# A change to a kernel

A Trainium2 kernel in Tile for eight cores. Each change is traced through the code before it is run; then its result is given, and at the end why.

## The reference

~~~python
import jax, jax.numpy as jnp
from jax import lax
import numpy as np
D_MODEL = 1024
BATCH = 1
SEQ = 2048
DEPTH = 1
CHUNK = 64
N_LEFT_CHUNKS = 8
A_HEADS = 8
A_HEAD_DIM = 64
A_WIDTH = A_HEADS * A_HEAD_DIM
REL_CLIP = 128
R_HEADS = 8
R_KEY_DIM = 64
R_VAL_DIM = 128
R_QK_WIDTH = R_HEADS * R_KEY_DIM
R_V_WIDTH = R_HEADS * R_VAL_DIM
ROPE_BASE = 10000.0
NORM_EPS = 1e-6
GN_EPS = 1e-5
NEG_INF = -1e30
IN_SPLITS = (A_WIDTH, A_WIDTH, A_WIDTH, A_WIDTH, R_QK_WIDTH, R_QK_WIDTH, R_V_WIDTH, R_V_WIDTH, D_MODEL, D_MODEL)
IN_WIDTH = 4 * A_WIDTH + 2 * R_QK_WIDTH + 2 * R_V_WIDTH + 2 * D_MODEL
kernel_name = "hybrid_chunk_attn_retention_gated"
def rms_norm(x, gain):
    xf = x.astype(jnp.float32)
    y = xf * lax.rsqrt(jnp.mean(xf * xf, axis=-1, keepdims=True) + NORM_EPS)
    return (y * gain.astype(jnp.float32)).astype(x.dtype)
def split_columns(proj):
    outs = []
    start = 0
    for width in IN_SPLITS:
        outs.append(proj[..., start:start + width])
        start += width
    return outs
def rotary(x, positions):
    half = x.shape[-1] // 2
    inv_freq = jnp.power(ROPE_BASE, -jnp.arange(half, dtype=jnp.float32) / half)
    ang = positions.astype(jnp.float32)[:, None] * inv_freq[None, :]
    cos = jnp.cos(ang)[None, :, None, :]
    sin = jnp.sin(ang)[None, :, None, :]
    x1 = x[..., :half].astype(jnp.float32)
    x2 = x[..., half:].astype(jnp.float32)
    out = jnp.concatenate([x1 * cos - x2 * sin, x1 * sin + x2 * cos], axis=-1)
    return out.astype(x.dtype)
def chunk_band_attention(q, k, v, rel_bias):
    B, S, H, d = q.shape
    n_chunks = S // CHUNK
    band = (N_LEFT_CHUNKS + 1) * CHUNK
    q_local = jnp.arange(CHUNK)
    p = jnp.arange(band)
    dist = q_local[:, None] + N_LEFT_CHUNKS * CHUNK - p[None, :]
    idx = jnp.clip(dist, -REL_CLIP, REL_CLIP) + REL_CLIP
    bias = rel_bias[:, idx].astype(jnp.float32)
    valid = (jnp.arange(n_chunks)[:, None] - N_LEFT_CHUNKS + p[None, :] // CHUNK) >= 0
    scale = d ** -0.5
    def one_sequence(args):
        qb, kb, vb = args
        qc = qb.reshape(n_chunks, CHUNK, H, d)
        pad = jnp.zeros((N_LEFT_CHUNKS, CHUNK, H, d), kb.dtype)
        kp = jnp.concatenate([pad, kb.reshape(n_chunks, CHUNK, H, d)], axis=0)
        vp = jnp.concatenate([pad, vb.reshape(n_chunks, CHUNK, H, d)], axis=0)
        k_band = jnp.concatenate([kp[i:i + n_chunks] for i in range(N_LEFT_CHUNKS + 1)], axis=1)
        v_band = jnp.concatenate([vp[i:i + n_chunks] for i in range(N_LEFT_CHUNKS + 1)], axis=1)
        s = jnp.einsum('nqhd,nkhd->nhqk', qc, k_band).astype(jnp.float32) * scale + bias[None]
        s = jnp.where(valid[:, None, None, :], s, NEG_INF)
        w = jax.nn.softmax(s, axis=-1).astype(vb.dtype)
        o = jnp.einsum('nhqk,nkhd->nqhd', w, v_band)
        return o.reshape(S, H, d)
    return lax.map(one_sequence, (q, k, v))
def retention_chunkwise(q, k, v, gn_gain):
    B, S, H, dk = q.shape
    dv = v.shape[-1]
    n_chunks = S // CHUNK
    log_gamma = jnp.log1p(-jnp.exp2(-5.0 - jnp.arange(H, dtype=jnp.float32)))
    j = jnp.arange(CHUNK, dtype=jnp.float32)
    intra_decay = jnp.exp(jnp.abs(j[:, None] - j[None, :])[None] * log_gamma[:, None, None])
    cross_decay = jnp.exp((j + 1.0)[None, :] * log_gamma[:, None])
    state_decay = jnp.exp((CHUNK - 1.0 - j)[None, :] * log_gamma[:, None])
    chunk_decay = jnp.exp(CHUNK * log_gamma)
    qc = q.reshape(B, n_chunks, CHUNK, H, dk) * (dk ** -0.5)
    kc = k.reshape(B, n_chunks, CHUNK, H, dk)
    vc = v.reshape(B, n_chunks, CHUNK, H, dv)
    s = jnp.einsum('bnqhd,bnkhd->bnhqk', qc, kc) * intra_decay
    o_intra = jnp.einsum('bnhqk,bnkhe->bnqhe', s, vc)
    kv = jnp.einsum('bnkhd,hk,bnkhe->nbhde', kc, state_decay, vc).astype(jnp.float32)
    def step(state, kv_n):
        return state * chunk_decay[None, :, None, None] + kv_n, state
    _, state_prev = lax.scan(step, jnp.zeros((B, H, dk, dv), jnp.float32), kv)
    o_cross = jnp.einsum('bnqhd,nbhde->bnqhe', qc, state_prev) * cross_decay.T[:, :, None]
    o = (o_intra + o_cross).astype(jnp.float32).reshape(B, S, H, dv)
    mean = jnp.mean(o, axis=-1, keepdims=True)
    var = jnp.mean(jnp.square(o - mean), axis=-1, keepdims=True)
    o = (o - mean) * lax.rsqrt(var + GN_EPS)
    o = o.reshape(B, S, H * dv) * gn_gain.astype(jnp.float32)
    return o.astype(v.dtype)
def setup_float32(seed: int = 0) -> dict:
    key = jax.random.key(0)
    ks = jax.random.split(key, 10)
    x = jax.random.normal(ks[0], (BATCH, SEQ, D_MODEL), jnp.float32)
    norm_gain = 1.0 + 0.01 * jax.random.normal(ks[1], (DEPTH, D_MODEL), jnp.float32)
    w_in = jax.random.normal(ks[2], (DEPTH, D_MODEL, IN_WIDTH), jnp.float32) * D_MODEL ** -0.5
    rel_bias = 0.5 * jax.random.normal(ks[3], (DEPTH, A_HEADS, 2 * REL_CLIP + 1), jnp.float32)
    gn_gain = 1.0 + 0.01 * jax.random.normal(ks[4], (DEPTH, R_V_WIDTH), jnp.float32)
    w_out_attn = jax.random.normal(ks[5], (DEPTH, A_WIDTH, D_MODEL), jnp.float32) * A_WIDTH ** -0.5
    w_out_ret = jax.random.normal(ks[6], (DEPTH, R_V_WIDTH, D_MODEL), jnp.float32) * R_V_WIDTH ** -0.5
    w_out = jax.random.normal(ks[7], (DEPTH, D_MODEL, D_MODEL), jnp.float32) * D_MODEL ** -0.5
    final_gain = 1.0 + 0.01 * jax.random.normal(ks[8], (D_MODEL,), jnp.float32)
    return {"x": x, "norm_gain": norm_gain, "w_in": w_in, "rel_bias": rel_bias,
            "gn_gain": gn_gain, "w_out_attn": w_out_attn, "w_out_ret": w_out_ret,
            "w_out": w_out, "final_gain": final_gain}
def reference_float32(x, norm_gain, w_in, rel_bias, gn_gain, w_out_attn, w_out_ret, w_out, final_gain):
    B, S, _ = x.shape
    positions = jnp.arange(S)
    for l in range(DEPTH):
        h = rms_norm(x, norm_gain[l])
        proj = jnp.einsum('bsd,df->bsf', h, w_in[l])
        q_a, k_a, v_a, g_a, q_r, k_r, v_r, g_r, m_a, m_r = split_columns(proj)
        o_a = chunk_band_attention(q_a.reshape(B, S, A_HEADS, A_HEAD_DIM),
                                   k_a.reshape(B, S, A_HEADS, A_HEAD_DIM),
                                   v_a.reshape(B, S, A_HEADS, A_HEAD_DIM),
                                   rel_bias[l]).reshape(B, S, A_WIDTH)
        branch_a = jnp.einsum('bsf,fd->bsd', o_a * jax.nn.silu(g_a), w_out_attn[l])
        qr = rotary(q_r.reshape(B, S, R_HEADS, R_KEY_DIM), positions)
        kr = rotary(k_r.reshape(B, S, R_HEADS, R_KEY_DIM), positions)
        o_r = retention_chunkwise(qr, kr, v_r.reshape(B, S, R_HEADS, R_VAL_DIM), gn_gain[l])
        branch_r = jnp.einsum('bsf,fd->bsd', o_r * jax.nn.silu(g_r), w_out_ret[l])
        mixed = jax.nn.sigmoid(m_a) * branch_a + jax.nn.sigmoid(m_r) * branch_r
        x = x + jnp.einsum('bsd,de->bse', mixed, w_out[l]).astype(x.dtype)
    return rms_norm(x, final_gain)
_drawn_inputs = setup_float32
def setup_float32(seed=0):
    import zlib
    import numpy as np
    out = dict(_drawn_inputs(seed))
    spreads = {}
    factors = {'norm_gain': 7.951, 'rel_bias': 5.108, 'gn_gain': 8.0, 'final_gain': 5.996}
    for name, (base, spread) in spreads.items():
        noise = np.random.default_rng([zlib.crc32(name.encode()), seed]).standard_normal(out[name].shape)
        drawn = base * np.exp(spread * noise) if base else spread * noise
        out[name] = __import__('jax').numpy.asarray(drawn.astype(out[name].dtype))
    for name, factor in factors.items():
        out[name] = (out[name] * factor).astype(out[name].dtype)
    return out
def setup_inputs():
    return {k: jnp.asarray(v).astype(jnp.bfloat16) for k, v in setup_float32(0).items()}
def reference(**inputs):
    out = reference_float32(**{k: v.astype(jnp.float32) for k, v in inputs.items()})
    return jax.tree.map(lambda v: v.astype(jnp.bfloat16), out)
~~~

## The kernel

This version passes the check below. Parts that the changes do not touch are left out, as marked.

~~~python
from contextlib import ExitStack
import ml_dtypes
import numpy as np
import concourse.bass as bass
import concourse.tile as tile
from concourse import mybir
from concourse.libnrt import PhysicalAddress
from concourse.replica_groups import get_dma_mask_from_physical, logical_to_physical_core_id
F32 = mybir.dt.float32
BF16 = mybir.dt.bfloat16
F16 = mybir.dt.float16
I32 = mybir.dt.int32
AF = mybir.ActivationFunctionType
ALU = mybir.AluOpType
AX = mybir.AxisListType
ENG = mybir.EngineType
BIG = 60000.0
GROUPS = [list(range(8))]
def input_shard_spec():
    return {"x": (None, ("core_a", "core_b", "hbm"), None)}
def _tables():
    h = np.arange(8, dtype=np.float64)
# ... lines 23 to 51 left out
        for half in range(2):
# ... lines 53 to 58 left out
    for r in range(8):
        for s in range(min(r, 7)):
            sw[r, :, s, :] = g128 ** (2 * (r - 1 - s))
    rep = lambda a: np.broadcast_to(a.reshape(1, 128, -1), (8, 128, a.size // 128))
    blobf = np.concatenate([rot, rep(kd), rep(g128), sw.reshape(8, 128, 28)], axis=2)
    eye = np.eye(128)
    blobh = np.concatenate([eye[::-1], 2 * eye, dmat.reshape(128, 1024), qd.reshape(128, 512)], axis=1)
    krows = np.broadcast_to(krows.reshape(8, 7, 3, 1, 256), (8, 7, 3, 8, 256)).reshape(8, 7, 6144)
    qrows = np.broadcast_to(qrows.reshape(7, 1, 256), (7, 8, 256)).reshape(7, 2048)
    return dict(
        krows=krows.astype(np.float16), qrows=qrows.astype(np.float16),
        blobf=np.ascontiguousarray(blobf.astype(np.float32)),
        blobh=blobh.astype(np.float16), ident=eye.astype(np.float16),
    )
def _peer(arm, rank):
    base = arm.logical - arm.logical % 8
    node = int(arm) // 128
    phys = logical_to_physical_core_id(base + rank, node % 4, trn_type="TRN2")
    return phys
def kernel(tc: tile.TileContext, ins: dict, outs: list) -> None:
    nc = tc.nc
    T = {n: nc.inline_tensor(a, name="tab_" + n) for n, a in _tables().items()}
    x, w_in = ins["x"], ins["w_in"]
    out = outs[0]
    pid = nc.partition_id()
    def send_to(cc, arm, rank, dst, src, sem):
        phys = _peer(arm, rank)
        mask = get_dma_mask_from_physical(arm.pa.phys % 128, phys % 128)
        pa = PhysicalAddress.from_phys(phys)
        cc.remote_dma(dst, src, remote_sem=sem, pid=pa.pnc, routing_id=arm.pa.rid, dma_engine_mask=mask)
        return bin(mask).count("1")
    def send_16(cc, arm, rank, dst, src, sem):
        mask = get_dma_mask_from_physical(arm.pa.phys % 128, _peer(arm, rank) % 128)
        if bin(mask).count("1") == 16:
            return send_to(cc, arm, rank, dst, src, sem)
        n = src.shape[-1] // 2
        return send_to(cc, arm, rank, dst[:, :n], src[:, :n], sem) + send_to(cc, arm, rank, dst[:, n:], src[:, n:], sem)
    with ExitStack() as es:
        P = lambda n, b=1: es.enter_context(tc.tile_pool(name=n, bufs=b))
        const = P("const")
        wring = P("wring", 8)
        main = P("main")
        work = P("work", 2)
        one = P("one", 1)
        psA = es.enter_context(tc.psum_pool(name="psA", bufs=2))
        psT = es.enter_context(tc.psum_pool(name="psT", bufs=1))
        psS = es.enter_context(tc.psum_pool(name="psS", bufs=1))
        psP = es.enter_context(tc.psum_pool(name="psP", bufs=2))
        psO = es.enter_context(tc.psum_pool(name="psO", bufs=1))
        dram = es.enter_context(tc.tile_pool(name="dram", bufs=1, space=bass.MemoryType.DRAM))
        es.enter_context(tc.manual_schedule(engines={ENG.PE, ENG.SP}))
        pace = dram.tile([32, 2], BF16, name="pace")
        loaded = []
        def new_w(shape=(128, 8, 512), name="w"):
            if len(loaded) >= 2:
                n = len(loaded)
                nc.sync.dma_start(out=pace[n:n + 1, :], in_=loaded[n - 2])
            t = wring.tile(list(shape), BF16, name=name, tag="w")
            loaded.append(t[127:128, shape[1] - 1, shape[2] - 2:shape[2]])
            return t
        wz = work.tile([128, 512], F16, name="wz", tag="pP")
        nc.vector.memset(wz[:], 0.0)
        wps = psA.tile([128, 512], F32, name="wps", tag="mm")
        for _ in range(14):
            nc.tensor.matmul(wps[:], lhsT=wz[:, 0:128], rhs=wz[:], start=True, stop=True)
        def load_w(src, kt):
            t = new_w()
            nc.sync.dma_start(out=t[:, :kt, :], in_=src)
            return t
        def win(c0):
            return w_in[0, :, c0:c0 + 512].rearrange("(kt p) c -> p kt c", p=128)
        def load_win(c0):
            return load_w(win(c0), 8)
        xt = main.tile([128, 2, 1024], BF16, name="xt")
        ident = const.tile([128, 128], F16, name="ident")
        gain8 = const.tile([16, 128], BF16, name="gain8")
        rel = const.tile([8, 257], BF16, name="rel")
        blobf = const.tile([128, 296], F32, name="blobf")
        blobh = const.tile([128, 1792], F16, name="blobh")
        Kaug = main.tile([71, 3, 8, 256], F16, name="Kaug")
        Qaug = main.tile([71, 8, 256], F16, name="Qaug")
        nc.sync.dma_start(out=xt[:, 0, :], in_=x[0, 0:128, :])
        nc.sync.dma_start(out=ident[:], in_=T["ident"][:, :])
        nc.sync.dma_start(out=xt[:, 1, :], in_=x[0, 128:256, :])
        nc.sync.dma_start(out=gain8[0:8, :], in_=ins["norm_gain"][0, :].rearrange("(kt p) -> kt p", p=128))
        nc.sync.dma_start(out=gain8[8:16, :], in_=ins["gn_gain"][0, :].rearrange("(kt p) -> kt p", p=128))
        wv = new_w()
        for hf in range(2):
            nc.sync.dma_start(out=wv[:, 4 * hf:4 * hf + 4, :], in_=win(1024)[:, 4 * hf:4 * hf + 4, :])
        nc.sync.dma_start(out=rel[:], in_=ins["rel_bias"][0, :, :])
        gain32 = const.tile([128, 16], F32, name="gain32")
        E = const.tile([8, 384], BF16, name="E")
        nc.gpsimd.tensor_copy(E[:, 0:256], rel[:, 1:257])
        nc.gpsimd.tensor_copy(E[:, 256:384], rel[:, 256:257].to_broadcast([8, 128]))
        Eh = const.tile([8, 128], F16, name="Eh")
        nc.gpsimd.tensor_copy(Eh[:], E[:, 256:384])
        pg = psP.tile([128, 16], F32, name="pgain", tag="st")
        nc.tensor.matmul(pg[:], lhsT=gain8[:], rhs=ident[0:16, 0:16], start=True, stop=True)
        nc.scalar.activation(gain32[:], pg[:], AF.Copy)
        wk = load_win(512)
        Ed = dram.tile([8, 384], BF16, name="Ed")
        nc.sync.dma_start(out=Ed[:], in_=E[:])
        Ehd = dram.tile([8, 128], F16, name="Ehd")
        nc.sync.dma_start(out=Ehd[:], in_=Eh[:])
        nc.sync.dma_start(out=Qaug[64:71, :, :].rearrange("p h q -> p (h q)"), in_=T["qrows"][:, :])
        nc.sync.dma_start(out=Kaug[64:71, :, :, :].rearrange("p s h k -> p (s h k)"), in_=T["krows"][bass.ds(pid, 1), :, :].rearrange("o p k -> p (o k)"))
        for b in range(2):
            nc.gpsimd.dma_start(out=Qaug[65 + b:66 + b, :, b * 128:(b + 1) * 128], in_=Ehd[:].unsqueeze(0))
        nc.sync.dma_start(out=blobf[:], in_=T["blobf"][bass.ds(pid, 1), :, :].rearrange("o p c -> p (o c)"))
        wkr = load_win(2560)
        BT = const.tile([128, 8, 256], BF16, name="BT")
        src = Ed[:, :]
        nc.sync.dma_start(out=BT[:], in_=bass.AP(src.tensor, src.offset, [[1, 128], [384, 8], [1, 256]]))
        wvr = [load_win(3072 + 512 * c) for c in range(2)]
        wq = load_win(0)
        wqr = load_win(2048)
        nc.sync.dma_start(out=blobh[:], in_=T["blobh"][:, :])
        rot = blobf[:, 0:256].rearrange("p (b c) -> p b c", b=2)
        kd = blobf[:, 256:264]
# ... lines 178 to 180 left out
        flip = blobh[:, 0:128]
        ident2 = blobh[:, 128:256]
        dmat = blobh[:, 256:1280].rearrange("p (h q) -> p h q", h=8)
        def rsqrt(dst, v, n):
            y = work.tile([128, 8], F32, name="rs_y")[:, :n]
            t = work.tile([128, 8], F32, name="rs_t")[:, :n]
            nc.vector.tensor_scalar(y.bitcast(I32), v.bitcast(I32), -0.5, float(0x5F3759DF), ALU.mult, ALU.add)
            for it in range(2):
                o = dst if it == 1 else y
                nc.vector.tensor_tensor(t, y, y, ALU.mult)
                nc.vector.scalar_tensor_tensor(t, t, -0.5, v, ALU.mult, ALU.mult)
                nc.vector.scalar_tensor_tensor(o, t, 1.5, y, ALU.add, ALU.mult)
        hTs = [main.tile([128, 4, 256], F16, name="hT%d" % i) for i in range(2)]
        def hT(kt, lo=0, hi=256):
            return hTs[kt // 4][:, kt % 4, lo:hi]
        rstd = const.tile([128, 2], F32, name="rstd")
        def norm(b):
            ss = work.tile([128, 2], F32, name="ss")
            junk = work.tile([128, 2, 512], BF16, name="junk", tag="pP")
            ms = work.tile([128, 1], F32, name="ms")
            if b == 0:
                nc.scalar.activation(junk[:, 0, :], xt[:, b, 0:512], AF.Square, accum_out=ss[:, 0:1])
                nc.vector.scalar_tensor_tensor(junk[:, 1, :], xt[:, b, 512:1024], 1.0, xt[:, b, 512:1024], ALU.mult, ALU.mult, accum_out=ss[:, 1:2])
                nc.vector.tensor_scalar(ms[:], ss[:, 1:2], 1.0 / 1024, 1e-6, ALU.mult, ALU.add)
                nc.vector.scalar_tensor_tensor(ms[:], ss[:, 0:1], 1.0 / 1024, ms[:], ALU.mult, ALU.add)
            else:
                nc.scalar.activation(junk[:], xt[:, b, :], AF.Square, accum_out=ss[:, 0:1])
                nc.vector.tensor_scalar(ms[:], ss[:, 0:1], 1.0 / 1024, 1e-6, ALU.mult, ALU.add)
            rsqrt(rstd[:, b:b + 1], ms[:], 1)
            hn = work.tile([128, 1024], F16, name="hn", tag="mixed", bufs=4)
            nc.vector.tensor_scalar(hn[:], xt[:, b, :], rstd[:, b:b + 1], None, ALU.mult)
            return hn
        def norm_T(b, hn):
            bs = slice(b * 128, (b + 1) * 128)
            for half in range(2):
                pool, tag = ((psT, "tr"), (psO, "o"))[half] if b == 0 else (psP, "st")
                pt = pool.tile([128, 4, 128], F16, name="pt", tag=tag)
# ... lines 218 to 229 left out
        Vwin = main.tile([128, 3, 2, 8, 64], F16, name="Vwin")
        def proj_tok(w, b):
            ps = psA.tile([128, 512], F32, name="psp", tag="mm")
            for kt in range(8):
                nc.tensor.matmul(ps[:], lhsT=hT(kt, b * 128, (b + 1) * 128), rhs=w[:, kt, :], start=(kt == 0), stop=(kt == 7))
            return ps
        def proj_feat(w, m2):
            ps = psA.tile([128, 2, 256], F32, name="psf", tag="mm")
            for i in range(2):
                m = 2 * m2 + i
                for kt in range(8):
                    nc.tensor.matmul(ps[:, i, :], lhsT=w[:, kt, m * 128:(m + 1) * 128], rhs=hT(kt), start=(kt == 0), stop=(kt == 7))
            return ps
# ... lines 243 to 247 left out
        for m2 in range(2):
# ... lines 249 to 252 left out
        with tc.collective(replica_groups=GROUPS, shared_outs=[Kaug[0:64, 0:2, :, :], Vwin[:, 0:2, :, :, :]], sems=1, alternate_barrier_sems=True) as cc:
            (rv,) = cc.sems
            for arm in tc.SwitchCoreId([ENG.Pool], n=256):
                r = arm.logical % 8
                inc = 0
                for t, flat in ((Vwin[:], "p b h d -> p (b h d)"), (Kaug[0:64, :, :, :], "p h k -> p (h k)")):
                    for d in (1, 2):
                        dst, src = t[:, 2 - d].rearrange(flat), t[:, 2].rearrange(flat)
                        inc += send_16(cc, arm, (r + d) % 8, dst, src, rv)
            cc.wait_inc(rv, inc, acquire=[Kaug[0:64, 0:2, :, :], Vwin[:, 0:2, :, :, :]])
        qk_tok = main.tile([128, 2, 2, 512], F16, name="qk_tok")
        def rope(ps, b, which):
            v = ps[:].rearrange("p (h d) -> p h d", h=8)
            t1 = work.tile([128, 8, 64], F32, name="t1", tag="t1")
            nc.vector.tensor_tensor(t1[:], v, rot[:, b, 0:64].unsqueeze(1).to_broadcast([128, 8, 64]), ALU.mult)
            t2 = work.tile([128, 8, 64], F32, name="t2", tag="t2")
            for hf in range(2):
                nc.vector.tensor_tensor(
                    t2[:, :, 32 * hf:32 * hf + 32], v[:, :, 32 - 32 * hf:64 - 32 * hf],
                    rot[:, b, 64 + 32 * hf:96 + 32 * hf].unsqueeze(1).to_broadcast([128, 8, 32]), ALU.mult)
            nc.gpsimd.tensor_tensor(
                qk_tok[:, b, which, :].rearrange("p (h d) -> p h d", h=8), t1[:], t2[:], ALU.add)
        for b in range(2):
            rope(proj_tok(wkr, b), b, 1)
        kw = main.tile([128, 2, 512], F16, name="kw")
# ... lines 278 to 282 left out
        vr = main.tile([128, 2, 1024], F16, name="vr")
# ... lines 284 to 287 left out
        KV0 = main.tile([128, 4, 128], F32, name="KV0")
        Csend = main.tile([128, 4, 128], BF16, name="Csend")
        gK = main.tile([128, 4, 128], F32, name="gK")
        def q_feat(m2):
            ps = proj_feat(wq, m2)
            for half in range(2):
                sl = slice(64 * half, 64 * half + 64)
                nc.scalar.activation(Qaug[0:64, 4 * m2 + half:4 * m2 + 4:2, :], ps[sl, :, :], AF.Copy, scale=0.125)
        q_feat(0)
        for b in range(2):
            for p2 in range(2):
                pool, tag = (psP, "st") if b == 0 else ((psT, "tr"), (psO, "o"))[p2]
                ps = pool.tile([128, 2, 256], F32, name="pskv", tag=tag)
# ... lines 301 to 313 left out
        Call_t = main.tile([128, 8, 512], BF16, name="Call", tag="ct")
        Call = Call_t[:]
        with tc.collective(replica_groups=GROUPS, shared_outs=[Call], sems=1) as cc:
            (rv,) = cc.sems
            inc = cc.remote_dma_broadcast_einops(Call, Csend[:].rearrange("p a e -> p (a e)"), remote_sem=rv, repeat="R p f -> S p R f")
            cc.wait_inc(rv, inc, acquire=[Call])
        q_feat(1)
        for b in range(2):
            rope(proj_tok(wqr, b), b, 0)
        ga = main.tile([128, 2, 512], F16, name="ga")
        gr = main.tile([128, 2, 1024], F16, name="gr")
        thms = {}
        def gate(ps, dst):
            th = work.tile([128, 512], F32, name="th", tag="th")
            nc.scalar.activation(th[:], ps[:], AF.Tanh, scale=0.5)
            nc.vector.scalar_tensor_tensor(dst, th[:], 1.0, ps[:], ALU.add, ALU.mult)
        def fillers():
            def steps(w, b, ps):
                for kt in range(8):
                    nc.tensor.matmul(ps[:], lhsT=hT(kt, b * 128, (b + 1) * 128), rhs=w[:, kt, :], start=(kt == 0), stop=(kt == 7))
                    yield
            for kind, col in (("ga", 1536), ("gr", 4096), ("gr", 4608)):
                w = load_win(col)
                for b in range(2):
                    ps = psA.tile([128, 512], F32, name="psp", tag="mm")
# ... lines 339 to 344 left out
            thm = thms[0] = main.tile([128, 2, 8, 256], BF16, name="thm", tag="ct")
            for c, which in ((0, 0), (0, 1), (1, 0), (1, 1)):
                w = load_win(5120 + 1024 * which + 512 * c)
                for m2 in range(2):
                    ps = psA.tile([128, 2, 256], F32, name="psf", tag="mm")
# ... lines 350 to 357 left out
        def fill(n):
            for _ in range(n):
                if next(fgen, "end") == "end":
                    return False
            return True
        go = [main.tile([128, 1536], F16, name="go%d" % b) for b in range(2)]
        recs, pPs, pTs = {}, {}, {}
        def at_S(b, h):
            sp = psS.tile([128, 1024], F32, name="sp", tag="s")
# ... lines 367 to 377 left out
            nm = work.tile([128, 1], F32, name="nm")
            nc.vector.tensor_reduce(nm[:], sp[:, 0:640], AX.X, ALU.max, negate=True)
            sm = work.tile([128, 1], F32, name="sme")
            pP = pPs[b, h] = work.tile([128, 640], F16, name="pP", tag="pP")
            nc.scalar.activation(pP[:], sp[:, 0:640], AF.Exp, bias=nm[:], accum_out=sm[:])
            rec = recs[b, h] = work.tile([128, 1], F32, name="rec", bufs=4)
            nc.vector.reciprocal(rec[:], sm[:])
        def at_T(b, h):
            tp = psP.tile([128, 5, 128], F16, name="tp", tag="st")
            for kb in range(5):
                nc.tensor.transpose(tp[:, kb, :], pPs[b, h][:, kb * 128:(kb + 1) * 128], ident[:])
            pT = pTs[b, h] = work.tile([128, 5, 128], F16, name="pT", tag="pT")
            if h % 2:
                nc.vector.tensor_copy(pT[:], tp[:])
            else:
                nc.scalar.activation(pT[:], tp[:], AF.Copy)
        def at_O(b, h):
            op = psO.tile([128, 64], F32, name="op", tag="o")
            for kb in range(5):
                nc.tensor.matmul(op[:], lhsT=pTs[b, h][:, kb, :], rhs=Vwin[:, (b + kb) // 2, (b + kb) % 2, h, :], start=(kb == 0), stop=(kb == 4))
            hs = slice(64 * h, 64 * h + 64)
            nc.vector.scalar_tensor_tensor(go[b][:, hs], op[:], recs[b, h][:], ga[:, b, hs], ALU.mult, ALU.mult)
        St = main.tile([128, 2, 4, 2, 128], BF16, name="St")
        qbd = main.tile([128, 2, 4, 2, 128], F16, name="qbd")
        nc.gpsimd.memset(St[:], 0.0)
        nc.gpsimd.memset(qbd[:], 0.0)
        acc = main.tile([128, 4, 128], F32, name="acc")
        for s in range(7):
            dst = acc if s == 0 else work.tile([128, 4, 128], F32, name="sacc", tag="t1")
# ... lines 407 to 409 left out
        for half in range(2):
            sl = slice(64 * half, 64 * half + 64)
            nc.gpsimd.tensor_copy(St[sl, 0, :, half, :], acc[sl, :, :])
            t = work.tile([128, 4, 128], F32, name="st1", tag="t1")
            nc.gpsimd.tensor_tensor(t[sl, :, :], acc[sl, :, :], g128[sl, :].unsqueeze(2).to_broadcast([64, 4, 128]), ALU.mult)
            nc.gpsimd.tensor_tensor(St[sl, 1, :, half, :], t[sl, :, :], KV0[sl, :, :], ALU.add)
        def retention(b):
            tq = psT.tile([128, 8, 128], F16, name="tq", tag="tr")
            for w in range(2):
                for pr in range(4):
                    nc.tensor.transpose(tq[:, 4 * w + pr, :], qk_tok[:, b, w, pr * 128:(pr + 1) * 128], ident[:])
            kT = work.tile([128, 4, 128], F16, name="kT")
            nc.scalar.activation(kT[:], tq[:, 4:8, :], AF.Copy)
            for half in range(2):
                sl = slice(64 * half, 64 * half + 64)
                nc.scalar.activation(qbd[sl, b, :, half, :], tq[sl, 0:4, :], AF.Copy)
            qwT = work.tile([128, 4, 128], F16, name="qwT")
            nc.vector.tensor_tensor(qwT[:], tq[:, 0:4, :], qd, ALU.mult)
            yield
            prs = []
            for hg in range(2):
                sp = psP.tile([128, 4, 128], F32, name="rs", tag="st")
                for i in range(2):
                    pr = 2 * hg + i
                    nc.tensor.matmul(sp[:, 2 * i:2 * i + 2, :], lhsT=kT[:, pr, :], rhs=qbd[:, b, pr, :, :], start=True, stop=True)
                pr_ = work.tile([128, 4, 128], F16, name="pr_")
                nc.vector.tensor_tensor(pr_[:], sp[:], dmat[:, 4 * hg:4 * hg + 4, :], ALU.mult)
                prs.append(pr_)
                yield
            for hg in range(2):
                op = psT.tile([128, 4, 128], F32, name="ro", tag="tr")
                for i in range(2):
                    pr = 2 * hg + i
                    nc.tensor.matmul(op[:, 2 * i:2 * i + 2, :], lhsT=qwT[:, pr, :], rhs=St[:, b, pr, :, :], start=(i == 0), stop=False, skip_group_check=True)
                for i in range(4):
                    h = 4 * hg + i
                    nc.tensor.matmul(op[:, i, :], lhsT=prs[hg][:, i, :], rhs=vr[:, b, h * 128:(h + 1) * 128], start=False, stop=True, skip_group_check=True)
                oc = work.tile([128, 4, 128], F32, name="oc", tag="t2")
                nc.scalar.activation(oc[:], op[:], AF.Copy)
                st6 = work.tile([128, 4, 6], F32, name="st6")
                mv = work.tile([128, 4, 2], F32, name="mv")
                for i in range(4):
                    nc.vector.bn_stats(st6[:, i, :], oc[:, i, :])
                for i in range(4):
                    nc.vector.bn_aggr(mv[:, i, :], st6[:, i, :])
                vv = work.tile([128, 4], F32, name="vv")
                nc.vector.tensor_scalar(vv[:], mv[:, :, 1], 4.0, 4e-5, ALU.mult, ALU.add)
                rs = work.tile([128, 4], F32, name="rsd")
                rsqrt(rs[:], vv[:], 4)
                nb = work.tile([128, 4], F32, name="nb")
                nc.vector.scalar_tensor_tensor(nb[:], mv[:, :, 0], -1.0, rs[:], ALU.mult, ALU.mult)
                orn = work.tile([128, 4, 128], F16, name="orn")
                for i in range(4):
                    nc.gpsimd.tensor_scalar(orn[:, i, :], oc[:, i, :], rs[:, i:i + 1], nb[:, i:i + 1], ALU.mult, ALU.add)
                nc.gpsimd.tensor_tensor(
                    go[b][:, 512 + 512 * hg:1024 + 512 * hg], orn[:].rearrange("p h e -> p (h e)"),
                    gr[:, b, 512 * hg:512 * hg + 512], ALU.mult)
                yield
        goT = [one.tile([128, 12, 128], F16, name="goT%d" % b) for b in range(2)]
        mT = [None, None]
        outw = {}
        def load_out():
            nc.sync.dma_start(out=fg[:], in_=ins["final_gain"][:].partition_broadcast(128))
            woa_t = new_w((128, 4, 1024), "woa")
            nc.sync.dma_start(out=woa_t[:], in_=ins["w_out_attn"][0, :, :].rearrange("(kt p) c -> p kt c", p=128))
            outw["a"] = [woa_t[:, :, c * 512:(c + 1) * 512] for c in range(2)]
            outw["r"] = [load_w(ins["w_out_ret"][0, :, c * 512:(c + 1) * 512].rearrange("(kt p) c -> p kt c", p=128), 8) for c in range(2)]
            outw["o"] = [load_w(ins["w_out"][0, :, c * 512:(c + 1) * 512].rearrange("(kt p) c -> p kt c", p=128), 8) for c in range(2)]
        fg = const.tile([128, 1024], BF16, name="fg")
        outr = out[0, :, :].rearrange("(r b p) d -> b p r d", r=8, b=2)
        def go_T(b, part):
            pool, tag = ((psO, "o"), (psT, "tr"), (psP, "st"))[part]
            pt = pool.tile([128, 4, 128], F16, name="pg", tag=tag)
            for i in range(4):
                f = 4 * part + i
                nc.tensor.transpose(pt[:, i, :], go[b][:, f * 128:(f + 1) * 128], ident[:])
            if part == 0:
                nc.vector.tensor_copy(goT[b][:, 0:4, :], pt[:])
            elif part == 1:
                nc.vector.tensor_tensor(goT[b][:, 4:8, :], pt[:], gain32[:, 8:12].unsqueeze(2).to_broadcast([128, 4, 128]), ALU.mult)
            else:
                for i in range(4):
                    nc.scalar.activation(goT[b][:, 8 + i, :], pt[:, i, :], AF.Copy, scale=gain32[:, 12 + i:13 + i])
        def branch(b, c):
            if c == 0:
                mT[b] = one.tile([128, 8, 128], F16, name="mT%d" % b)
            pa = psA.tile([128, 4, 128], F32, name="pa", tag="mm")
            pr = psA.tile([128, 4, 128], F32, name="prr", tag="mm")
            for ps, lo, n, w in ((pa, 0, 4, outw["a"][c]), (pr, 4, 8, outw["r"][c])):
                for f in range(4):
                    for kt in range(n):
                        nc.tensor.matmul(ps[:, f, :], lhsT=w[:, kt, f * 128:(f + 1) * 128], rhs=goT[b][:, lo + kt, :], start=(kt == 0), stop=(kt == n - 1))
            th = thms[0][:, :, 4 * c:4 * c + 4, b * 128:(b + 1) * 128]
            ta = one.tile([128, 4, 128], F16, name="ta")
            nc.vector.scalar_tensor_tensor(ta[:], th[:, 0], 1.0, pa[:], ALU.add, ALU.mult)
            tr = one.tile([128, 4, 128], F16, name="trr")
            nc.vector.scalar_tensor_tensor(tr[:], th[:, 1], 1.0, pr[:], ALU.add, ALU.mult)
            nc.vector.tensor_tensor(mT[b][:, 4 * c:4 * c + 4, :], ta[:], tr[:], ALU.add)
        yfs, s2s, pys = {}, {}, {}
        rfs = [const.tile([128, 1], F32, name="rf%d" % b) for b in range(2)]
        rfo = const.tile([128, 8], F32, name="rfo")
        def wout(b, c, half):
            if half == 0:
                pys[b, c] = psA.tile([128, 512], F32, name="py", tag="mm")
                if b == 1:
                    nc.tensor.matmul(pys[b, c][:], lhsT=ident2, rhs=xt[:, b, c * 512:(c + 1) * 512], start=True, stop=False)
            py = pys[b, c]
            for kt in range(4 * half, 4 * half + 4):
                nc.tensor.matmul(py[:], lhsT=mT[b][:, kt, :], rhs=outw["o"][c][:, kt, :], start=(kt == 0 and b == 0), stop=(kt == 7))
            if half == 0:
                return
            if c == 0:
                s2s[b] = work.tile([128, 2], F32, name="s2")
                yfs[b] = [work.tile([128, 512], F32 if b == 0 else BF16, name="yf", tag=t) for t in ("t1", "t2")]
            cs = slice(c * 512, (c + 1) * 512)
            jk = work.tile([128, 512], BF16, name="jk", tag="pT")
            if b == 1:
                nc.vector.scalar_tensor_tensor(yfs[b][c][:], py[:], 0.5, fg[:, cs], ALU.mult, ALU.mult)
                nc.scalar.activation(jk[:], py[:], AF.Square, scale=0.5, accum_out=s2s[b][:, c:c + 1])
            else:
                y = work.tile([128, 512], F32, name="y", tag="th")
                nc.vector.scalar_tensor_tensor(y[:], py[:], 0.5, xt[:, b, cs], ALU.mult, ALU.add)
                nc.scalar.activation(jk[:], y[:], AF.Square, accum_out=s2s[b][:, c:c + 1])
                nc.gpsimd.tensor_tensor(yfs[b][c][:], y[:], fg[:, cs], ALU.mult)
            sm = s2s[b][:, 0:1]
            if c == 0:
                nc.vector.tensor_scalar(sm, sm, 1.0 / 1024, 1e-6, ALU.mult, ALU.add)
            else:
                nc.vector.scalar_tensor_tensor(sm, s2s[b][:, 1:2], 1.0 / 1024, sm, ALU.mult, ALU.add)
                rf = rfs[b]
                rsqrt(rf[:], sm, 1)
                if b == 0:
                    orow = work.tile([128, 1024], BF16, name="orow", tag="mixed", bufs=4)
                    nc.scalar.activation(orow[:, 0:512], yfs[b][0][:], AF.Copy, scale=rf[:])
                    nc.vector.tensor_scalar(orow[:, 512:1024], yfs[b][1][:], rf[:], None, ALU.mult)
                    return orow
        RANKS = (1, 2, 4, 3, 5, 6, 7)
        def inc_of(arm, q):
            return bin(get_dma_mask_from_physical(_peer(arm, q) % 128, arm.pa.phys % 128)).count("1")
        def gather0(cc, sems, orow, og):
            for arm in tc.SwitchCoreId([ENG.Pool, ENG.SP], n=256):
                r = arm.logical % 8
                if r == 0:
                    cc.wait_entry_barrier(synchronizes=shared)
                    nc.sync.dma_start(out=outr[0][:, 0, :], in_=orow[:])
                    for q in RANKS:
                        cc.wait_inc(sems[q - 1], inc_of(arm, q), acquire=[og[q // 4][:, q % 4, :]])
                        nc.sync.dma_start(out=outr[0][:, q, :], in_=og[q // 4][:, q % 4, :])
                else:
                    send_to(cc, arm, 0, og[r // 4][:, r % 4, :], orow[:], sems[r - 1])
        def send1(cc, sems, c, og):
            for arm in tc.SwitchCoreId([ENG.Pool], n=256):
                r = arm.logical % 8
                if r:
                    send_to(cc, arm, 0, og[r // 4][:, r % 4, c * 512:(c + 1) * 512], yfs[1][c][:], sems[r - 1])
        def gather1(cc, sems, og):
            for arm in tc.SwitchCoreId([ENG.Pool, ENG.SP, ENG.DVE], n=256):
                r = arm.logical % 8
                if r == 0:
                    for q in (0,) + RANKS:
                        row = work.tile([128, 1024], BF16, name="row", tag="mixed", bufs=4)
                        if q == 0:
                            for c in range(2):
                                nc.vector.tensor_scalar(row[:, c * 512:(c + 1) * 512], yfs[1][c][:], rfs[1][:], None, ALU.mult)
                        else:
                            cc.wait_inc(sems[q - 1], 3 * inc_of(arm, q), acquire=[og[q // 4][:, q % 4, :], rfo[:, q:q + 1]])
                            nc.vector.tensor_scalar(row[:], og[q // 4][:, q % 4, :], rfo[:, q:q + 1], None, ALU.mult)
                        nc.sync.dma_start(out=outr[1][:, q, :], in_=row[:])
                else:
                    send_to(cc, arm, 0, rfo[:, r:r + 1], rfs[1][:], sems[r - 1])
        ret = [retention(0), retention(1)]
        heads = [(b, h) for b in range(2) for h in range(8)]
        pieces = {t: 0 for t in (4, 5, 6, 8, 9)} | {t: 1 for t in (10, 11, 12, 13, 14)}
        for t in range(16):
            at_S(*heads[t])
            fill(3)
            if t >= 1:
                at_T(*heads[t - 1])
            fill(5 if t == 0 else 2)
            if t in pieces:
                next(ret[pieces[t]], None)
            if t >= 2:
                at_O(*heads[t - 2])
            fill(2)
            if t == 12:
                go_T(0, 0)
                go_T(0, 1)
            if t == 13:
                go_T(0, 2)
        next(ret[1], None)
        load_out()
        ogs = [[wring.tile([128, 4, 1024], BF16, name="og", tag="w") for c in range(2)] for b in range(2)]
        while fill(4):
            pass
        shared = [t[:] for l in ogs for t in l] + [rfo[:]]
        with tc.collective(replica_groups=GROUPS, shared_outs=shared, sems=14, alternate_barrier_sems=True) as cc:
            branch(0, 0)
            at_T(*heads[15])
            at_O(*heads[14])
            branch(0, 1)
            at_O(*heads[15])
            go_T(1, 1)
            go_T(1, 2)
            wout(0, 0, 0)
            go_T(1, 0)
            wout(0, 1, 0)
            wout(0, 0, 1)
            o0 = wout(0, 1, 1)
            gather0(cc, cc.sems[0:7], o0, ogs[0])
            branch(1, 0)
            branch(1, 1)
            wout(1, 0, 0)
            wout(1, 1, 0)
            wout(1, 0, 1)
            send1(cc, cc.sems[7:14], 0, ogs[1])
            wout(1, 1, 1)
            send1(cc, cc.sems[7:14], 1, ogs[1])
            gather1(cc, cc.sems[7:14], ogs[1])
~~~

## The check

Each version is built for the chip and then run in the instruction-level simulator with its race detector on. The run must end, and the outputs must be finite and agree with the reference within bounds. A version can fail by a data race, a semaphore race, a deadlock, NaN or inf, wrong values, a read of memory that it has not written, or a refusal by the build. The simulator fills memory that was never written with NaN and refuses most reads of bytes that still belong to an earlier tile. Tile gives a tile its slot at its first write; tiles of one tag take their slots in the order in which the code first writes them, while other ready work may be reordered; a deadlock over slots is found when the kernel is built.

## Change 1, to the kernel above

~~~diff
--- before.py
+++ after.py
@@ -135,7 +135,7 @@
         rel = const.tile([8, 257], BF16, name="rel")
         blobf = const.tile([128, 296], F32, name="blobf")
         blobh = const.tile([128, 1792], F16, name="blobh")
-        Kaug = main.tile([71, 3, 8, 256], F16, name="Kaug")
+        Kaug = main.tile([128, 7182], F16, name="Kaug", tag="kaug")[0:71, 0:6144].rearrange("p (s h k) -> p s h k", s=3, h=8)
         Qaug = main.tile([71, 8, 256], F16, name="Qaug")
         nc.sync.dma_start(out=xt[:, 0, :], in_=x[0, 0:128, :])
         nc.sync.dma_start(out=ident[:], in_=T["ident"][:, :])
@@ -506,43 +506,71 @@
             nc.vector.scalar_tensor_tensor(tr[:], th[:, 1], 1.0, pr[:], ALU.add, ALU.mult)
             nc.vector.tensor_tensor(mT[b][:, 4 * c:4 * c + 4, :], ta[:], tr[:], ALU.add)
         yfs, s2s, pys = {}, {}, {}
-        rfs = [const.tile([128, 1], F32, name="rf%d" % b) for b in range(2)]
-        rfo = const.tile([128, 8], F32, name="rfo")
-        def wout(b, c, half):
+        s4 = const.tile([128, 4], F32, name="s4")
+        sv = const.tile([128, 1], F32, name="sv")
+        rfh = const.tile([128, 1], F32, name="rfh")
+        y0 = const.tile([128, 512], BF16, name="y0")
+        yA = const.tile([128, 256], F32, name="yA")
+        m2 = const.tile([128, 514], BF16, name="m2")
+        rf1 = m2[:, 512:514].bitcast(F32)
+        def wout0(c, half):
             if half == 0:
-                pys[b, c] = psA.tile([128, 512], F32, name="py", tag="mm")
-                if b == 1:
-                    nc.tensor.matmul(pys[b, c][:], lhsT=ident2, rhs=xt[:, b, c * 512:(c + 1) * 512], start=True, stop=False)
-            py = pys[b, c]
+                pys[c] = psA.tile([128, 512], F32, name="py", tag="mm")
+            py = pys[c]
             for kt in range(4 * half, 4 * half + 4):
-                nc.tensor.matmul(py[:], lhsT=mT[b][:, kt, :], rhs=outw["o"][c][:, kt, :], start=(kt == 0 and b == 0), stop=(kt == 7))
+                nc.tensor.matmul(py[:], lhsT=mT[0][:, kt, :], rhs=outw["o"][c][:, kt, :], start=(kt == 0), stop=(kt == 7))
             if half == 0:
                 return
             if c == 0:
-                s2s[b] = work.tile([128, 2], F32, name="s2")
-                yfs[b] = [work.tile([128, 512], F32 if b == 0 else BF16, name="yf", tag=t) for t in ("t1", "t2")]
+                s2s[0] = work.tile([128, 2], F32, name="s2")
+                yfs[0] = [work.tile([128, 512], F32, name="yf", tag=t) for t in ("t1", "t2")]
             cs = slice(c * 512, (c + 1) * 512)
             jk = work.tile([128, 512], BF16, name="jk", tag="pT")
-            if b == 1:
-                nc.vector.scalar_tensor_tensor(yfs[b][c][:], py[:], 0.5, fg[:, cs], ALU.mult, ALU.mult)
-                nc.scalar.activation(jk[:], py[:], AF.Square, scale=0.5, accum_out=s2s[b][:, c:c + 1])
-            else:
-                y = work.tile([128, 512], F32, name="y", tag="th")
-                nc.vector.scalar_tensor_tensor(y[:], py[:], 0.5, xt[:, b, cs], ALU.mult, ALU.add)
-                nc.scalar.activation(jk[:], y[:], AF.Square, accum_out=s2s[b][:, c:c + 1])
-                nc.gpsimd.tensor_tensor(yfs[b][c][:], y[:], fg[:, cs], ALU.mult)
-            sm = s2s[b][:, 0:1]
+            y = work.tile([128, 512], F32, name="y", tag="th")
+            nc.vector.scalar_tensor_tensor(y[:], py[:], 0.5, xt[:, 0, cs], ALU.mult, ALU.add)
+            nc.scalar.activation(jk[:], y[:], AF.Square, accum_out=s2s[0][:, c:c + 1])
+            nc.gpsimd.tensor_tensor(yfs[0][c][:], y[:], fg[:, cs], ALU.mult)
+            sm = s2s[0][:, 0:1]
             if c == 0:
                 nc.vector.tensor_scalar(sm, sm, 1.0 / 1024, 1e-6, ALU.mult, ALU.add)
             else:
-                nc.vector.scalar_tensor_tensor(sm, s2s[b][:, 1:2], 1.0 / 1024, sm, ALU.mult, ALU.add)
-                rf = rfs[b]
+                nc.vector.scalar_tensor_tensor(sm, s2s[0][:, 1:2], 1.0 / 1024, sm, ALU.mult, ALU.add)
+                rf = work.tile([128, 1], F32, name="rf")
                 rsqrt(rf[:], sm, 1)
-                if b == 0:
-                    orow = work.tile([128, 1024], BF16, name="orow", tag="mixed", bufs=4)
-                    nc.scalar.activation(orow[:, 0:512], yfs[b][0][:], AF.Copy, scale=rf[:])
-                    nc.vector.tensor_scalar(orow[:, 512:1024], yfs[b][1][:], rf[:], None, ALU.mult)
-                    return orow
+                orow = work.tile([128, 1024], BF16, name="orow", tag="mixed", bufs=4)
+                nc.scalar.activation(orow[:, 0:512], yfs[0][0][:], AF.Copy, scale=rf[:])
+                nc.vector.tensor_scalar(orow[:, 512:1024], yfs[0][1][:], rf[:], None, ALU.mult)
+                return orow
+        q4 = lambda g: slice(g * 256, (g + 1) * 256)
+        def wout1(g, half):
+            c = g // 2
+            if half == 0:
+                pool, tag = ((psA, "mm"), (psP, "st"))[g % 2]
+                pys[2 + g] = pool.tile([128, 256], F32, name="py", tag=tag)
+                nc.tensor.matmul(pys[2 + g][:], lhsT=ident2, rhs=xt[:, 1, q4(g)], start=True, stop=False)
+            py = pys[2 + g]
+            for kt in range(4 * half, 4 * half + 4):
+                nc.tensor.matmul(py[:], lhsT=mT[1][:, kt, :], rhs=outw["o"][c][:, kt, 256 * (g % 2):256 * (g % 2) + 256], start=False, stop=(kt == 7))
+            if half == 0:
+                return
+            jk = work.tile([128, 256], BF16, name="jk", tag="pT")
+            square = lambda: nc.scalar.activation(jk[:], py[:], AF.Square, scale=0.5, accum_out=s4[:, g:g + 1])
+            if g < 2:
+                nc.vector.scalar_tensor_tensor(y0[:, q4(g)], py[:], 0.5, fg[:, q4(g)], ALU.mult, ALU.mult)
+                square()
+            else:
+                square()
+            if g == 2:
+                nc.vector.scalar_tensor_tensor(yA[:], py[:], 0.5, fg[:, q4(g)], ALU.mult, ALU.mult)
+            if g == 0:
+                nc.vector.tensor_scalar(sv[:], s4[:, 0:1], 1.0 / 1024, 1e-6, ALU.mult, ALU.add)
+            else:
+                nc.vector.scalar_tensor_tensor(sv[:], s4[:, g:g + 1], 1.0 / 1024, sv[:], ALU.mult, ALU.add)
+            if g == 3:
+                rsqrt(rf1, sv[:], 1)
+                nc.vector.tensor_scalar(rfh[:], rf1, 0.5, None, ALU.mult)
+                nc.scalar.activation(m2[:, 0:256], yA[:], AF.Copy, scale=rf1)
+                nc.vector.scalar_tensor_tensor(m2[:, 256:512], py[:], rfh[:], fg[:, q4(g)], ALU.mult, ALU.mult)
         RANKS = (1, 2, 4, 3, 5, 6, 7)
         def inc_of(arm, q):
             return bin(get_dma_mask_from_physical(_peer(arm, q) % 128, arm.pa.phys % 128)).count("1")
@@ -557,26 +585,24 @@
                         nc.sync.dma_start(out=outr[0][:, q, :], in_=og[q // 4][:, q % 4, :])
                 else:
                     send_to(cc, arm, 0, og[r // 4][:, r % 4, :], orow[:], sems[r - 1])
-        def send1(cc, sems, c, og):
+        def send1(cc, sems, c):
             for arm in tc.SwitchCoreId([ENG.Pool], n=256):
                 r = arm.logical % 8
                 if r:
-                    send_to(cc, arm, 0, og[r // 4][:, r % 4, c * 512:(c + 1) * 512], yfs[1][c][:], sems[r - 1])
-        def gather1(cc, sems, og):
+                    dst = og1[:, r - 1, 0:512] if c == 0 else og1[:, r - 1, 512:1026]
+                    send_to(cc, arm, 0, dst, (y0 if c == 0 else m2)[:], sems[r - 1])
+        def gather1(cc, sems):
             for arm in tc.SwitchCoreId([ENG.Pool, ENG.SP, ENG.DVE], n=256):
                 r = arm.logical % 8
                 if r == 0:
-                    for q in (0,) + RANKS:
-                        row = work.tile([128, 1024], BF16, name="row", tag="mixed", bufs=4)
-                        if q == 0:
-                            for c in range(2):
-                                nc.vector.tensor_scalar(row[:, c * 512:(c + 1) * 512], yfs[1][c][:], rfs[1][:], None, ALU.mult)
-                        else:
-                            cc.wait_inc(sems[q - 1], 3 * inc_of(arm, q), acquire=[og[q // 4][:, q % 4, :], rfo[:, q:q + 1]])
-                            nc.vector.tensor_scalar(row[:], og[q // 4][:, q % 4, :], rfo[:, q:q + 1], None, ALU.mult)
-                        nc.sync.dma_start(out=outr[1][:, q, :], in_=row[:])
-                else:
-                    send_to(cc, arm, 0, rfo[:, r:r + 1], rfs[1][:], sems[r - 1])
+                    nc.vector.tensor_scalar(y0[:], y0[:], rf1, None, ALU.mult)
+                    nc.sync.dma_start(out=outr[1][:, 0, 0:512], in_=y0[:])
+                    nc.sync.dma_start(out=outr[1][:, 0, 512:1024], in_=m2[:, 0:512])
+                    for q in RANKS:
+                        row = og1[:, q - 1, :]
+                        cc.wait_inc(sems[q - 1], 2 * inc_of(arm, q), acquire=[row])
+                        nc.vector.tensor_scalar(row[:, 0:512], row[:, 0:512], row[:, 1024:1026].bitcast(F32), None, ALU.mult)
+                        nc.sync.dma_start(out=outr[1][:, q, :], in_=row[:, 0:1024])
         ret = [retention(0), retention(1)]
         heads = [(b, h) for b in range(2) for h in range(8)]
         pieces = {t: 0 for t in (4, 5, 6, 8, 9)} | {t: 1 for t in (10, 11, 12, 13, 14)}
@@ -598,10 +624,11 @@
                 go_T(0, 2)
         next(ret[1], None)
         load_out()
-        ogs = [[wring.tile([128, 4, 1024], BF16, name="og", tag="w") for c in range(2)] for b in range(2)]
+        og0 = [wring.tile([128, 4, 1024], BF16, name="og", tag="w") for c in range(2)]
+        og1 = main.tile([128, 7, 1026], BF16, name="og1", tag="kaug")
         while fill(4):
             pass
-        shared = [t[:] for l in ogs for t in l] + [rfo[:]]
+        shared = [t[:] for t in og0] + [og1[:]]
         with tc.collective(replica_groups=GROUPS, shared_outs=shared, sems=14, alternate_barrier_sems=True) as cc:
             branch(0, 0)
             at_T(*heads[15])
@@ -610,18 +637,18 @@
             at_O(*heads[15])
             go_T(1, 1)
             go_T(1, 2)
-            wout(0, 0, 0)
+            wout0(0, 0)
             go_T(1, 0)
-            wout(0, 1, 0)
-            wout(0, 0, 1)
-            o0 = wout(0, 1, 1)
-            gather0(cc, cc.sems[0:7], o0, ogs[0])
+            wout0(1, 0)
+            wout0(0, 1)
+            o0 = wout0(1, 1)
+            gather0(cc, cc.sems[0:7], o0, og0)
             branch(1, 0)
             branch(1, 1)
-            wout(1, 0, 0)
-            wout(1, 1, 0)
-            wout(1, 0, 1)
-            send1(cc, cc.sems[7:14], 0, ogs[1])
-            wout(1, 1, 1)
-            send1(cc, cc.sems[7:14], 1, ogs[1])
-            gather1(cc, cc.sems[7:14], ogs[1])
+            for g in range(4):
+                wout1(g, 0)
+            for g in range(4):
+                wout1(g, 1)
+                if g % 2:
+                    send1(cc, cc.sems[7:14], g // 2)
+            gather1(cc, cc.sems[7:14])
~~~

### Trace

1. The diff, in order.
 - `Kaug` becomes a view of a [128, 7182] F16 tile under tag "kaug" in `main` (one buffer).
 - `rfs` and `rfo` go; `s4`, `sv`, `rfh`, `y0`, `yA`, `m2` join `const`; `rf1` is a float32 view of `m2[:, 512:514]`.
 - `wout` splits into `wout0` (block 0) and `wout1` (block 1 in four 256-column quarters, on psA "mm" and psP "st").
 - `send1` sends `y0`, then `m2`; `gather1` waits for two sends instead of three and scales in place.
 - `og1` [128, 7, 1026] BF16 replaces two ring tiles and uses tag "kaug"; `shared` and the closing calls follow.

2. The `Kaug` view. 3·8·256 = 6144 elements, so `[0:71, 0:6144]` rearranges to (71, 3, 8, 256). Printed uses index it in four dimensions; merging `"p s h k -> p (s h k)"` stays contiguous, with partition step 7182. Columns 6144 to 7181 are never written; does anything read them? Every printed access goes through the view, so none does. The lines of `at_S` that read `Kaug` are left out, but the name and shape are unchanged.

3. Sharing the slot. `og1` is 7·1026 = 7182 two-byte elements, exactly the size of the first tile. Its first write is the collective's, after `at_S(*heads[15])`, the last `Kaug` reader. Could a remote rank write before core 0 has finished reading `Kaug`? `shared` contains `og1[:]`, so the entry barrier covers it, and Tile holds the slot until `Kaug`'s accessors finish, its own sends in the first collective included. Could that deadlock? Inside the collective only `at_T(15)`, `at_O(14)` and `at_O(15)` remain, and these use `pP`, `pT` and `Vwin`. PE already has every S matmul ahead of them. There is no cycle.

4. Space, since the code looks full. Per partition, with 32 B padding:
 - `const`: 12864 old + 32+32+32+1024+1024+1056 = 16064.
 - `wring`: 8·8192 = 65536.
 - `main`: 78880, with 14368 for "kaug" and 8192 for "ct".
 - `work`: about 36416.
 - `one`: 12288.
The sum is 209184, against about 212992 (224 KiB less the 16 KiB descriptor carve-out that the Trainium skill's SBUF page gives). About 3.8 KB is left. Left-out lines could hold another tile, so this closes on the printed lines only, and stays a small risk.

5. PSUM for `wout1`. The first loop takes g=0 psA, g=1 psP, g=2 psA, g=3 psP: two tiles in each two-buffer tag. psA's earlier holders are `pa` and `prr` of `branch(1, 1)`, freed by DVE reads that depend on nothing later. psP's last holder is `go_T(1, 2)`, freed by ScalarE copies. Each quarter opens with `start=True` on the `ident2` matmul in its own bank, and the eight others use `start=False`. The Trainium skill's PSUM page says `first_mm` clears a whole bank; do two open groups share one? Four tiles in four banks mean no clear reaches another group. ScalarE and VectorE reads of one `py` follow one another, since Tile serialises same-bank accesses.

6. Arithmetic of block 1. `py` holds 2x plus twice the output product. `square()` gives (0.5·py)² into `s4[:, g]`. `sv` starts at s/1024 + 1e-6 for g=0 and adds s/1024 for g=1, 2 and 3. At g=3 `rsqrt(rf1, sv[:], 1)` writes the float32 result. Columns:
 - g=0,1: `y0[:, 0:512]` = 0.5·py·fg, unscaled.
 - g=2: `yA`, then `m2[:, 0:256] = yA·rf1`.
 - g=3: `m2[:, 256:512] = py·rfh·fg`, with rfh = 0.5·rf.
Weights are `256 * (g % 2)` within `outw["o"][g // 2]`: g=3 takes columns 768 to 1023. `mT[1]` chunks 0–3 and 4–7 are written by the two branches beforehand. The values agree with the reference.

7. The float32 view. In `m2`, byte 1024 of a 1028-byte row is a multiple of 4. In `og1`, row q−1 begins at 2052·(q−1) bytes and the scale lies at +2048: 2048 for q=1, 8204 for q=4, 14360 for q=7. All are multiples of 4, and the partition step of 7182 two-byte elements halves to 3591. The operands start element-aligned.

8. Names. Is `m2` still needed as a loop index after it becomes a tile? `proj_feat` and `q_feat` take it as a parameter and `fillers` binds its own. `pys` keys 0, 1 and 2..5 do not clash. `wout0` returns `orow`, whose `rf` is a work tile with no later reader.

9. Semaphores. A rank r sends `y0` after g=1 and `m2` after g=3, each raising `sems[r - 1]` by the mask's bit count. `2 * inc_of(arm, q)` is therefore the full total, so no partial completion can meet it. The third send, of `rfs`, went together with the factor 3. Semaphores 0–6 belong to `gather0`, 7–13 to this one. Arms with r ≠ 0 are now empty in `gather1`, the shape `send1` has for r = 0.

10. In-place work on core 0. `y0` is scaled by `rf1` on DVE; are its sends still reading? Core 0's arm in `send1` sends nothing, and on other ranks nothing rewrites `y0`. For `og1`, `acquire=[row]` covers all 1026 columns, the scale included. DVE multiplies 0:512, then SP stores 0:1024, which Tile orders. No later remote write targets that row. `m2[:, 0:512]` is stored after its ScalarE and DVE writers.

11. First reads. `y0` is full after g=1. `m2` has 0:256, 256:512 and 512:514 written before its send, so its 514 columns are all defined. Could the float32 scale, carried through a BF16 copy, be damaged? A copy between equal dtypes moves bytes. Its low half may spell a BF16 NaN in some partitions: 896 values at about 1 in 256 make a few likely. No arithmetic reads those halves as BF16, since the multiply takes the `bitcast(F32)` view and the output store stops at 1024. Only a finiteness check on DMA payloads would object, which the printed lines do not show.

12. Operands. `scalar_tensor_tensor` with `py` has one PSUM input beside SBUF `fg`, within VectorE's limit. `scale=rf1` and `rfh[:]` are [128, 1] float32 pointers. GpSimd touches no PSUM here.

13. Weighing. No certain fault was found. The riskiest new access is the remote write into bytes that held `Kaug`; `shared = [t[:] for t in og0] + [og1[:]]` with the slot release closes it. Remaining doubts are the NaN-like halves of the packed scale and the thin space margin. The forecast is a pass.

Verdict before the run: it passes the check (chance of passing: 68 in 100).

### Result

The version produced NaN or inf.

~~~text
concourse.bass_interp.WorkerFailure: Worker process crashed during simulation: 2 (exit code 1)
Worker 2 raised bass_rust.NonfiniteError: m2_1966 has 2 nan elements, 0.0030398832684824903%
~~~

## Trying a fix

Step 11 found this fault. The 0.00304 percent is 2 of 128·514 elements, so rank 1's whole-`m2` send reads the BF16 halves of `rf1`. The payload needs finite BF16 numbers: a rounded scale and its remainder, added again on core 0; `y0` carries none.

~~~diff
--- before.py
+++ after.py
@@ -513,5 +513,5 @@
         yA = const.tile([128, 256], F32, name="yA")
         m2 = const.tile([128, 514], BF16, name="m2")
-        rf1 = m2[:, 512:514].bitcast(F32)
+        rf1 = const.tile([128, 1], F32, name="rf1")[:]
         def wout0(c, half):
             if half == 0:
@@ -569,4 +569,6 @@
             if g == 3:
                 rsqrt(rf1, sv[:], 1)
+                nc.vector.tensor_copy(m2[:, 512:513], rf1)
+                nc.vector.scalar_tensor_tensor(m2[:, 513:514], m2[:, 512:513], -1.0, rf1, ALU.mult, ALU.add)
                 nc.vector.tensor_scalar(rfh[:], rf1, 0.5, None, ALU.mult)
                 nc.scalar.activation(m2[:, 0:256], yA[:], AF.Copy, scale=rf1)
@@ -602,5 +604,7 @@
                         row = og1[:, q - 1, :]
                         cc.wait_inc(sems[q - 1], 2 * inc_of(arm, q), acquire=[row])
-                        nc.vector.tensor_scalar(row[:, 0:512], row[:, 0:512], row[:, 1024:1026].bitcast(F32), None, ALU.mult)
+                        sc = work.tile([128, 1], F32, name="sc")
+                        nc.vector.scalar_tensor_tensor(sc[:], row[:, 1024:1025], 1.0, row[:, 1025:1026], ALU.mult, ALU.add)
+                        nc.vector.tensor_scalar(row[:, 0:512], row[:, 0:512], sc[:], None, ALU.mult)
                         nc.sync.dma_start(out=outr[1][:, q, :], in_=row[:, 0:1024])
         ret = [retention(0), retention(1)]
~~~

Both trailing columns now hold finite BF16 numbers, and their sum keeps about 16 bits of the scale, ample for a BF16 output. Send sizes and semaphore counts stay as they were. `rf1` and two `sc` buffers add 96 bytes per partition, small against the 3.8 KB left. The main risk is a fault in the shared "kaug" slot or in the final gather that the NaN stop hid. Chance of passing: 80 in 100.

The patched version passed the check.

The pass confirms that the BF16 halves of `rf1` were the fault, and `og1` in the shared slot builds and passes; the patched version was not run on a chip. The split removes what the check reported, since `m2` now holds only finite numbers. It repairs nothing that a chip would meet: the bytes of the float32 scale would have arrived intact, so the patch only quiets the check. It gives up the exact float32 scale for the first 512 columns of ranks 1 to 7 and adds VectorE instructions. The forecast's "3.8 KB left" repeats step 4; the printed lines leave about 3.5 KB. No other place needs mending.

## Why change 1 failed

The printed check lists "NaN or inf" as a way to fail and does not limit it to the outputs, so a `remote_dma` source read as BF16 has to be finite as BF16. The passing kernel kept to this by sending `rfs[1][:]` as F32 into F32 `rfo`.

On a chip only the checker objects: source and destination dtypes agree, the Trainium skill's DMA page describes the default operation as a memcpy, and no arithmetic reads those halves as BF16.

The trace in hindsight. Step 11 reached the cause and then set it aside: "Only a finiteness check on DMA payloads would object, which the printed lines do not show." The printed check names "NaN or inf" as a failure of its own, beside the demand that the outputs be finite. It was assumed that only arithmetic and the final output are tested.

The step's own numbers should have decided the forecast. At about 1 in 256 per low half (infinities included), 896 sent halves give about 3.5 non-finite ones, and the chance of none is about 3 %. Treating that as a leftover doubt in step 13, with 68 for a pass, did not follow from it.

Step 4 also miscounted: the old `const` tiles that are printed and kept come to 13088 bytes, not 12864, so the sum is 209408 and about 3.5 KB is left, which still fits. Two recounts hold: offsets 2048, 8204 and 14360 for the scale in step 7, and `2 * inc_of(arm, q)` for two sends in step 9. Step 13's thin space margin was no fault either: the patched version adds 96 bytes per partition and still builds.

To carry over. When a change packs a float32 into columns of a BF16 tile and then sends or copies the whole tile under BF16, count how many halves can spell NaN: a check that tests values on the way sees the operand in the dtype of the view through which it is read, so the value should travel as float32 in a send of its own, or its bytes under an integer type, or the value as a sum of finite BF16 numbers where the lost bits do not matter.
